# Prompt attention stage: transpose units issued in groups of two on the tensor and vector engines, with score slices, masks, weighing and block finishing moved to group boundaries

A Trainium2 kernel in raw Bass, reviewed for correctness before it was run.

## The reference

~~~python
import functools
import jax, jax.numpy as jnp
from jax import lax
import numpy as np
D_MODEL = 1024
BATCH = 1
SEQ = 2048
DEPTH = 1
DEC_BATCH = 8
DEC_SEQ = 4
PAST_LEN = 4096
PAGE_SIZE = 128
R_HEADS = 8
R_HEAD_DIM = 64
R_WIDTH = R_HEADS * R_HEAD_DIM
DECAY_RANK = 64
ICLR_RANK = 64
SHIFT_WIDTH = 3 * R_WIDTH + DECAY_RANK + ICLR_RANK
GN_EPS = 64e-5
A_HEADS = 8
A_KV_HEADS = 2
A_HEAD_DIM = 64
A_WIDTH = A_HEADS * A_HEAD_DIM
A_GROUP = A_HEADS // A_KV_HEADS
KV_WIDTH = A_KV_HEADS * A_HEAD_DIM
IDX_HEADS = 8
IDX_DIM = 32
TOPK_MAX = 256
Q_BLOCK = 128
PLE_DIM = 256
RMS_EPS = 1e-6
SPLITS = (SHIFT_WIDTH, R_WIDTH, A_WIDTH, KV_WIDTH, KV_WIDTH, IDX_HEADS * IDX_DIM, IDX_DIM, IDX_HEADS, A_WIDTH, D_MODEL, D_MODEL)
N_IN_COLS = SHIFT_WIDTH + R_WIDTH + 2 * A_WIDTH + 2 * KV_WIDTH + IDX_HEADS * IDX_DIM + IDX_DIM + IDX_HEADS + 2 * D_MODEL
kernel_name = "rwkv7_dsa_gated_hybrid_step"
def _split(z, sizes):
    out, start = [], 0
    for s in sizes:
        out.append(z[..., start:start + s])
        start += s
    return out
def rms_norm(x, g):
    xf = x.astype(jnp.float32)
    y = xf * lax.rsqrt(jnp.mean(xf * xf, axis=-1, keepdims=True) + RMS_EPS)
    return (y * g.astype(jnp.float32)).astype(x.dtype)
def rwkv7_scan(r, decay, k, v, kk, kka, s0):
    def step(s, inp):
        r_t, w_t, k_t, v_t, kk_t, kka_t = inp
        s_kk = jnp.einsum('bhvk,bhk->bhv', s, kk_t)
        s = s * w_t[:, :, None, :] - s_kk[..., None] * kka_t[:, :, None, :] + v_t[..., None] * k_t[:, :, None, :]
        return s, jnp.einsum('bhvk,bhk->bhv', s, r_t)
    xs = tuple(jnp.swapaxes(t, 0, 1) for t in (r, decay, k, v, kk, kka))
    s_final, ys = lax.scan(step, s0, xs)
    return jnp.swapaxes(ys, 0, 1), s_final
def rwkv7_branch(zs, zg, shift0, s0, mu_shift, w0, w2, a0, a2, k_k, k_a, r_k, lnx_g, lnx_b):
    f32 = jnp.float32
    B, T, _ = zs.shape
    prev = jnp.concatenate([shift0[:, None, :].astype(zs.dtype), zs[:, :-1]], axis=1)
    xs = zs + (prev - zs) * mu_shift
    r, k, v, zw, za = _split(xs, (R_WIDTH, R_WIDTH, R_WIDTH, DECAY_RANK, ICLR_RANK))
    w_log = -jax.nn.softplus(-(w0 + jnp.tanh(zw) @ w2).astype(f32)) - 0.5
    decay = jnp.exp(-jnp.exp(w_log))
    a = jax.nn.sigmoid((a0 + za @ a2).astype(f32))
    hd = lambda t: t.astype(f32).reshape(B, T, R_HEADS, R_HEAD_DIM)
    ph = lambda t: t.astype(f32).reshape(R_HEADS, R_HEAD_DIM)
    r, k, v, decay, a = hd(r), hd(k), hd(v), hd(decay), hd(a)
    kk = k * ph(k_k)
    kk = kk / jnp.maximum(jnp.sqrt(jnp.sum(kk * kk, axis=-1, keepdims=True)), 1e-12)
    k = k * (1.0 + (a - 1.0) * ph(k_a))
    y, s_final = rwkv7_scan(r, decay, k, v, kk, kk * a, s0.astype(f32))
    mean = jnp.mean(y, axis=-1, keepdims=True)
    var = jnp.mean(jnp.square(y - mean), axis=-1, keepdims=True)
    y = (y - mean) * lax.rsqrt(var + GN_EPS) * ph(lnx_g) + ph(lnx_b)
    y = y + jnp.sum(r * k * r_k.astype(f32), axis=-1, keepdims=True) * v
    y = y.reshape(B, T, R_WIDTH).astype(zs.dtype) * jax.nn.silu(zg)
    return y, s_final, zs[:, -1]
def _index_scores(qi, ki, wi):
    dots = jnp.einsum('bqhd,bsd->bqhs', qi.astype(jnp.float32), ki.astype(jnp.float32))
    return jnp.einsum('bqhs,bqh->bqs', jax.nn.relu(dots), wi.astype(jnp.float32))
def _sparse_attend(q, kv_sel, valid):
    B, Q = q.shape[:2]
    qg = q.astype(jnp.float32).reshape(B, Q, A_KV_HEADS, A_GROUP, A_HEAD_DIM)
    ks = kv_sel[:, :, :, 0].astype(jnp.float32)
    vs = kv_sel[:, :, :, 1].astype(jnp.float32)
    s = jnp.einsum('bqkgd,bqnkd->bqkgn', qg, ks) * (A_HEAD_DIM ** -0.5)
    s = jnp.where(valid[:, :, None, None, :], s, -jnp.inf)
    p = jax.nn.softmax(s, axis=-1)
    o = jnp.einsum('bqkgn,bqnkd->bqkgd', p, vs)
    return o.reshape(B, Q, A_WIDTH).astype(q.dtype)
def dsa_prompt(q, kv, qi, ki, wi):
    B, T = q.shape[:2]
    n_sel = min(TOPK_MAX, T // 4)
    key_pos = jnp.arange(T)
    bidx = jnp.arange(B)[:, None, None]
    def block(t0):
        qb = lax.dynamic_slice_in_dim(q, t0, Q_BLOCK, axis=1)
        qib = lax.dynamic_slice_in_dim(qi, t0, Q_BLOCK, axis=1)
        wib = lax.dynamic_slice_in_dim(wi, t0, Q_BLOCK, axis=1)
        q_pos = t0 + jnp.arange(Q_BLOCK)
        scores = _index_scores(qib, ki, wib)
        causal = key_pos[None, :] <= q_pos[:, None]
        _, sel = lax.top_k(jnp.where(causal[None], scores, -jnp.inf), n_sel)
        kv_sel = kv[bidx, sel]
        valid = sel <= q_pos[None, :, None]
        return _sparse_attend(qb, kv_sel, valid)
    out = lax.map(block, jnp.arange(0, T, Q_BLOCK))
    return jnp.moveaxis(out, 0, 1).reshape(B, T, A_WIDTH)
def dsa_sample(q, kv, qi, ki, wi, cache_kv, cache_idx_k, page_table):
    Bd, Tn = q.shape[:2]
    n_pages = page_table.shape[1]
    past = n_pages * PAGE_SIZE
    L = past + Tn
    n_sel = min(TOPK_MAX, L // 4)
    ki_past = cache_idx_k[page_table].reshape(Bd, past, IDX_DIM)
    ki_all = jnp.concatenate([ki_past.astype(ki.dtype), ki], axis=1)
    scores = _index_scores(qi, ki_all, wi)
    q_pos = past + jnp.arange(Tn)
    causal = jnp.arange(L)[None, :] <= q_pos[:, None]
    _, sel = lax.top_k(jnp.where(causal[None], scores, -jnp.inf), n_sel)
    bidx = jnp.arange(Bd)[:, None, None]
    sel_past = jnp.minimum(sel, past - 1)
    phys = page_table[bidx, sel_past // PAGE_SIZE]
    kv_past = cache_kv[phys, sel_past % PAGE_SIZE]
    kv_new = kv[bidx, jnp.clip(sel - past, 0, Tn - 1)]
    kv_sel = jnp.where((sel < past)[..., None, None, None], kv_past.astype(kv.dtype), kv_new)
    valid = sel <= q_pos[None, :, None]
    return _sparse_attend(q, kv_sel, valid)
def hybrid_layer(x, p, shift0, s0, attend, g_pre, w_in, mu_shift, w0, w2, a0, a2, k_k, k_a, r_k,
                 lnx_g, lnx_b, w_out_rwkv, w_out_dsa, w_out, g_post, w_ple, w_ple_gate):
    B, T, _ = x.shape
    h = rms_norm(x, g_pre)
    z = h @ w_in
    zs, zg_r, q, k, v, qi, ki, wi, zg_a, m_r, m_a = _split(z, SPLITS)
    y_r, s_new, shift_new = rwkv7_branch(zs, zg_r, shift0, s0, mu_shift, w0, w2, a0, a2,
                                         k_k, k_a, r_k, lnx_g, lnx_b)
    kv = jnp.stack([k.reshape(B, T, A_KV_HEADS, A_HEAD_DIM), v.reshape(B, T, A_KV_HEADS, A_HEAD_DIM)], axis=2)
    y_a = attend(q.reshape(B, T, A_HEADS, A_HEAD_DIM), kv, qi.reshape(B, T, IDX_HEADS, IDX_DIM), ki,
                 wi * ((IDX_HEADS * IDX_DIM) ** -0.5))
    y_a = y_a * jax.nn.silu(zg_a)
    merged = jax.nn.sigmoid(m_r) * (y_r @ w_out_rwkv) + jax.nn.sigmoid(m_a) * (y_a @ w_out_dsa)
    x = x + rms_norm(merged @ w_out, g_post)
    x = x + (p @ w_ple) * jax.nn.sigmoid(x @ w_ple_gate)
    return x, kv, ki, s_new, shift_new
def setup_inputs(seed: int = 0) -> dict:
    key = jax.random.key(seed)
    ks = jax.random.split(key, 32)
    f32 = jnp.float32
    nrm = lambda i, shape, scale: jax.random.normal(ks[i], shape, f32) * scale
    n_pages = PAST_LEN // PAGE_SIZE
    n_used = DEC_BATCH * n_pages
    n_phys = (n_used * 5) // 4
    perm = jax.random.permutation(ks[0], n_phys)
    page_table = perm[:n_used].reshape(DEC_BATCH, n_pages).astype(jnp.int32)
    return {
        'x_prompt': nrm(1, (BATCH, SEQ, D_MODEL), 1.0),
        'x_sample': nrm(2, (DEC_BATCH, DEC_SEQ, D_MODEL), 1.0),
        'p_prompt': nrm(3, (DEPTH, BATCH, SEQ, PLE_DIM), 1.0),
        'p_sample': nrm(4, (DEPTH, DEC_BATCH, DEC_SEQ, PLE_DIM), 1.0),
        'state_rwkv': nrm(5, (DEPTH, DEC_BATCH, R_HEADS, R_HEAD_DIM, R_HEAD_DIM), 0.5),
        'state_shift': nrm(6, (DEPTH, DEC_BATCH, SHIFT_WIDTH), 1.0),
        'cache_kv': nrm(7, (DEPTH, n_phys, PAGE_SIZE, 2, A_KV_HEADS, A_HEAD_DIM), 1.0),
        'cache_idx_k': nrm(8, (DEPTH, n_phys, PAGE_SIZE, IDX_DIM), 1.0),
        'page_table': page_table,
        'g_pre': 1.0 + nrm(9, (DEPTH, D_MODEL), 0.1),
        'w_in': nrm(10, (DEPTH, D_MODEL, N_IN_COLS), D_MODEL ** -0.5),
        'mu_shift': jax.random.uniform(ks[11], (DEPTH, SHIFT_WIDTH), f32),
        'w0': nrm(12, (DEPTH, R_WIDTH), 0.5),
        'w2': nrm(13, (DEPTH, DECAY_RANK, R_WIDTH), DECAY_RANK ** -0.5),
        'a0': nrm(14, (DEPTH, R_WIDTH), 0.1),
        'a2': nrm(15, (DEPTH, ICLR_RANK, R_WIDTH), ICLR_RANK ** -0.5),
        'k_k': 1.0 + nrm(16, (DEPTH, R_WIDTH), 0.1),
        'k_a': 1.0 + nrm(17, (DEPTH, R_WIDTH), 0.1),
        'r_k': nrm(18, (DEPTH, R_HEADS, R_HEAD_DIM), 0.1),
        'lnx_g': 1.0 + nrm(19, (DEPTH, R_WIDTH), 0.1),
        'lnx_b': nrm(20, (DEPTH, R_WIDTH), 0.01),
        'w_out_rwkv': nrm(21, (DEPTH, R_WIDTH, D_MODEL), R_WIDTH ** -0.5),
        'w_out_dsa': nrm(22, (DEPTH, A_WIDTH, D_MODEL), A_WIDTH ** -0.5),
        'w_out': nrm(23, (DEPTH, D_MODEL, D_MODEL), D_MODEL ** -0.5),
        'g_post': 1.0 + nrm(24, (DEPTH, D_MODEL), 0.1),
        'w_ple': nrm(25, (DEPTH, PLE_DIM, D_MODEL), PLE_DIM ** -0.5),
        'w_ple_gate': nrm(26, (DEPTH, D_MODEL, D_MODEL), D_MODEL ** -0.5),
    }
def reference(x_prompt, x_sample, p_prompt, p_sample, state_rwkv, state_shift, cache_kv, cache_idx_k,
              page_table, g_pre, w_in, mu_shift, w0, w2, a0, a2, k_k, k_a, r_k, lnx_g, lnx_b,
              w_out_rwkv, w_out_dsa, w_out, g_post, w_ple, w_ple_gate):
    yp, ys = x_prompt, x_sample
    bp = x_prompt.shape[0]
    kvp, ikp, srp, shp, kvs, iks, srs, shs = [], [], [], [], [], [], [], []
    for l in range(DEPTH):
        yp, kv_l, ik_l, s_l, sh_l = hybrid_layer(
            yp, p_prompt[l],
            jnp.zeros((bp, SHIFT_WIDTH), x_prompt.dtype),
            jnp.zeros((bp, R_HEADS, R_HEAD_DIM, R_HEAD_DIM), jnp.float32),
            dsa_prompt,
            g_pre[l], w_in[l], mu_shift[l], w0[l], w2[l], a0[l], a2[l], k_k[l], k_a[l], r_k[l],
            lnx_g[l], lnx_b[l], w_out_rwkv[l], w_out_dsa[l], w_out[l], g_post[l], w_ple[l], w_ple_gate[l])
        kvp.append(kv_l); ikp.append(ik_l); srp.append(s_l); shp.append(sh_l)
        attend_s = functools.partial(dsa_sample, cache_kv=cache_kv[l], cache_idx_k=cache_idx_k[l],
                                     page_table=page_table)
        ys, kv_l, ik_l, s_l, sh_l = hybrid_layer(
            ys, p_sample[l], state_shift[l], state_rwkv[l], attend_s,
            g_pre[l], w_in[l], mu_shift[l], w0[l], w2[l], a0[l], a2[l], k_k[l], k_a[l], r_k[l],
            lnx_g[l], lnx_b[l], w_out_rwkv[l], w_out_dsa[l], w_out[l], g_post[l], w_ple[l], w_ple_gate[l])
        kvs.append(kv_l); iks.append(ik_l); srs.append(s_l); shs.append(sh_l)
    return (yp, ys, jnp.stack(kvp), jnp.stack(ikp), jnp.stack(srp), jnp.stack(shp),
            jnp.stack(kvs), jnp.stack(iks), jnp.stack(srs), jnp.stack(shs))
_drawn_inputs = setup_inputs
def setup_inputs(seed=0):
    import zlib
    import numpy as np
    out = dict(_drawn_inputs(seed))
    spreads = {}
    factors = {'k_k': 2.72, 'lnx_b': 8.0}
    for name, (base, spread) in spreads.items():
        noise = np.random.default_rng([zlib.crc32(name.encode()), seed]).standard_normal(out[name].shape)
        drawn = base * np.exp(spread * noise) if base else spread * noise
        out[name] = __import__('jax').numpy.asarray(drawn.astype(out[name].dtype))
    for name, factor in factors.items():
        out[name] = (out[name] * factor).astype(out[name].dtype)
    return out
~~~

## The kernel before

This version passed the check below.

Parts that the change does not touch are left out, as marked.

~~~python
import concourse.bass as bass
import concourse.mybir as mybir
import numpy as np
from contextlib import ExitStack
F32 = mybir.dt.float32
BF16 = mybir.dt.bfloat16
I32 = mybir.dt.int32
U8 = mybir.dt.uint8
ALU = mybir.AluOpType
ACT = mybir.ActivationFunctionType
AX = mybir.AxisListType
D, T, PL = 1024, 2048, 256
SB, ST, PAST, PAGE = 8, 4, 4096, 128
NS = SB * ST
RH, HD, RW, SHIFT = 8, 64, 512, 1664
AH, KVH, G = 8, 2, 4
IH, ID = 8, 32
TOPK = 256
RMS_EPS, GN_EPS = 1e-6, 64e-5
P = 128
KD = D // P
NT = T // P
TG = T // 512
HT_W = T + NS
CG, CW = 5, HT_W // 5
CP = T - (CG - 1) * CW
Z_SHIFT, Z_GR, Z_Q, Z_K, Z_V, Z_QI, Z_KW, Z_GA, Z_MR, Z_MA, NB = 0, 13, 17, 21, 22, 23, 25, 26, 30, 38, 46
C_KW = Z_KW * P
C_GA = C_KW + ID + IH
# ... lines 30 to 35 left out
PR = {}
# ... lines 37 to 41 left out
NPAR = _row
L_S = PAST + ST
LQ = L_S // 4
QUARTERS = [(slice(NS * j, NS * j + NS), slice(LQ * j, LQ * j + LQ)) for j in range(4)]
LOW = -3.0e38
# ... lines 47 to 63 left out
class Stage:
# ... lines 65 to 74 left out
    def sb(self, name, shape, dt=F32):
        return self.ctx.enter_context(self.nc.sbuf_tensor(f"{self.name}_{name}", shape, dt))
    def ps(self, name, shape=(P, 512), dt=F32):
        return self.ctx.enter_context(self.nc.psum_tensor(f"{self.name}_{name}", list(shape), dt))
    def sem(self, name):
        self.used.append(self.nc.alloc_semaphore(f"{self.name}_{name}"))
# ... lines 81 to 87 left out
SCORE_W = score_slice(NT)
A_BLOCKS = tuple(range(Z_K, Z_K + 5))
B_BLOCKS = tuple(range(0, Z_K)) + tuple(range(Z_GA, NB))
NA, NBB = len(A_BLOCKS), len(B_BLOCKS)
B_STEPS = NBB * CG * KD
# ... lines 93 to 110 left out
def stage_front(nc, t, k, h_t, z_t, z_s, w_idx, w_idx_s, scores, part):
    NPG = PAST // PAGE
    NPH = t["cache_idx_k"].shape[1]
    with Stage(nc, "fro") as s:
# ... lines 115 to 161 left out
        wc = nc.dram_tensor("fro_w", [NS, IH], F32).ap()
# ... lines 163 to 169 left out
        KEY_BLOCKS = (Z_K, Z_V, Z_KW)
        WID = 2 * P + ID + IH
# ... lines 172 to 491 left out
        def _(dve):
# ... lines 493 to 618 left out
            chain.link(dve.tensor_scalar(need[:, :], count[:, :], -1.0, float(TOPK), ALU.mult, ALU.add))
            def mask(sc, n, th, left):
                chain.link(dve.tensor_scalar(tie[:, 0:n], sc, th, None, ALU.is_equal))
                chain.link(dve.tensor_tensor_scan(rank[:, 0:n], tie[:, 0:n], tie[:, 0:n], 0.0, ALU.add, ALU.max))
# ... lines 623 to 646 left out
class RwkvFeatures:
# ... lines 648 to 685 left out
    def square_sum(self, dve, it, ss):
        dve.wait_ge(self.f_ss, it + 1)
        dve.tensor_scalar(self.norm[:, :, :], ss, 1e-24, None, ALU.max).then_inc(self.f_max, 1)
    def mixed_key(self, dve, it):
        dve.wait_ge(self.f_mix2, it + 1)
# ... lines 691 to 696 left out
    def inverse_norm(self, dve, it):
        dve.wait_ge(self.f_sqrt, it + 1)
        dve.reciprocal(self.norm[:, :, :], self.norm[:, :, :]).then_inc(self.f_inv, 1)
    def unit_key(self, dve, it):
        dve.wait_ge(self.f_inv, it + 1)
# ... lines 702 to 752 left out
class GroupNorm:
    def __init__(self, s, k, m):
        self.k, self.m = k, m
        E = [P, 4, m]
# ... lines 757 to 769 left out
    def sum_squares(self, pe, it, out):
        pe.wait_ge(self.g_sq, it + 1)
        pe.matmul(out, self.k.heads[:, :], self.ysq[:, :, :].rearrange("p a c -> p (a c)"), start=True, stop=True)\
          .then_inc(self.g_vsum, 1)
    def half_tanh(self, act, it, zg):
        act.activation(self.gth[:, :, :], zg, ACT.Tanh, scale=0.5).then_inc(self.g_th, 1)
        act.wait_ge(self.g_th, it + 1)
        act.activation(self.gth[:, :, :], self.gth[:, :, :], ACT.Copy, scale=0.5).then_inc(self.g_half, 1)
# ... lines 778 to 780 left out
    def deviation(self, act, it, squares):
        act.wait_ge(self.g_vsum, it + 1)
        act.activation(self.mean[:, :, :], squares, ACT.Sqrt, bias=self.k.gn_eps[:, :], scale=1.0 / HD).then_inc(self.g_std, 1)
    def silu(self, dve, it, zg):
        dve.wait_ge(self.g_half, it + 1)
        dve.scalar_tensor_tensor(self.gate[:, :, :], self.gth[:, :, :], 0.5, zg, ALU.add, ALU.mult).then_inc(self.g_sil, 1)
    def centre(self, dve, it, sums):
        dve.wait_ge(self.g_msum, it + 1)
        dve.tensor_scalar(self.mean[:, :, :], sums, -1.0 / HD, None, ALU.mult).then_inc(self.g_mean, 1)
        dve.wait_ge(self.g_mean, it + 1)
        dve.tensor_tensor(self.y[:, :, :], self.y[:, :, :], self.mean[:, :, :], ALU.add).then_inc(self.g_cent, 1)
    def inverse(self, dve, it):
        dve.wait_ge(self.g_std, it + 1)
        dve.reciprocal(self.mean[:, :, :], self.mean[:, :, :]).then_inc(self.g_inv, 1)
    def add_bias(self, eng, it, bonus):
        eng.tensor_tensor(self.bias[:, :, :], bonus, self.par("lnx_b"), ALU.add).then_inc(self.g_bias, 1)
    def finish(self, eng, it, out):
        y = self.y[:, :, :]
        eng.wait_ge(self.g_inv, it + 1)
# ... lines 800 to 806 left out
        eng.wait_ge(self.g_sil, it + 1)
        eng.tensor_tensor(out, y, self.gate[:, :, :], ALU.mult).then_inc(self.g_out, 1)
def decay_half():
    return -0.5 * float(np.exp(-0.5))
def decay_half():
    return -0.5 * float(np.exp(-0.5))
def stage_rwkv(nc, t, k, z_t, y_t):
    C = 32
    NC = P // C
    BLK = 2 * NC
    with Stage(nc, "rwk") as s:
        E = [P, 4, P]
# ... lines 819 to 879 left out
        X_PARTS = (slice(0, 7), slice(7, 13))
# ... lines 881 to 895 left out
        HEADS = [(p, e) for p in range(4) for e in range(2)]
        ROUNDS = range(-3, NT + 1)
# ... lines 898 to 900 left out
        def _(sp):
            sp.dma_start(w2a2[0:64, :], t["w2"][0]).then_inc(loaded, 16)
            sp.dma_start(w2a2[64:P, :], t["a2"][0]).then_inc(loaded, 16)
            for m in range(NT + 4):
# ... lines 905 to 915 left out
                if e >= 0:
                    if e >= 2:
                        sp.wait_ge(gate_ok, e - 1)
                    sp.dma_start(zg[e % 2][:, :, :], g_rows[:, :, e * P + 1:e * P + 1 + P]).then_inc(zg_in[e % 2], 16)
            with nc.allow_non_contiguous_dma(reason="the last token's column"):
                sp.dma_start(t["shift_prompt"].rearrange("l b (j p) -> (l b j) p", p=P)[:, :, None],
# ... lines 922 to 928 left out
        def _(pool):
# ... lines 930 to 979 left out
            def put_out(e):
                pool.wait_ge(y2_ok, e + 1)
                pool.wait_ge(gate_ok, e + 1)
                if e:
                    pool.wait_ge(stored, 16 * e)
                pool.tensor_tensor(y_out[:, :, :], y_2[:, :, :], gate[:, :, :], ALU.mult).then_inc(y_out_ok, 1)
                pool.wait_ge(y_out_ok, e + 1)
                pool.dma_start(y_rows[:, :, e * P:e * P + P], y_out[:, :, :]).then_inc(stored, 16)
# ... lines 988 to 1015 left out
        def _(pe):
            def low_rank(m):
                pe.wait_ge(tanhed, m + 1)
                pe.wait_ge(mixed, 3 * m + 3)
                if m:
# ... lines 1021 to 1233 left out
        def _(act):
# ... lines 1235 to 1244 left out
            def squash(m):
                act.wait_ge(mixed, 3 * m + 3)
                if m:
                    act.wait_ge(lowed, m)
                act.activation(tza[:, :], xs[m % 2][0:64, 12, :], ACT.Tanh).then_inc(tanhed, 1)
            def raw_keys(m):
                act.wait_ge(mixed, 3 * m + 3)
# ... lines 1252 to 1340 left out
            def gate_tanh(e):
                act.wait_ge(zg_in[e % 2], 16 * (e // 2) + 16)
                if e:
                    act.wait_ge(gate_ok, e)
                act.activation(g_th[:, :, :], zg[e % 2][:, :, :], ACT.Tanh, scale=0.5).then_inc(gth_ok, 1)
            act.wait_ge(set_up, 1)
            for n in ROUNDS:
# ... lines 1348 to 1405 left out
        def _(dve):
# ... lines 1407 to 1442 left out
            def clamp(m):
                dve.wait_ge(k_summed, m + 1)
                if m:
                    dve.wait_ge(rnb_ok, m)
                dve.tensor_scalar(nrm[:, :], zz[:, 1, 0:8], 1e-24, None, ALU.max).then_inc(clamped, 1)
            def invert(m):
                dve.wait_ge(rooted, m + 1)
                dve.reciprocal(nrm[:, :], nrm[:, :]).then_inc(inverted, 1)
            def unit_key(m):
                dve.wait_ge(normed, m + 1)
# ... lines 1453 to 1475 left out
            def scaled_rows(m):
# ... lines 1477 to 1480 left out
                dve.tensor_tensor(a[:, :, :, 1, :], e_in[:, :, :, 1:C + 1], chunked(xs[m % 2][:, 0:4, :]), ALU.mult).then_inc(r_ok, 1)
            def mask(m):
                dve.wait_ge(grammed, m + 1)
                if m >= 2:
# ... lines 1485 to 1540 left out
            def invert_y(e):
                dve.wait_ge(dev_ok, e + 1)
                dve.reciprocal(y_var[:, :], y_var[:, :]).then_inc(idev_ok, 1)
            def normal_y(e):
                dve.wait_ge(idev_ok, e + 1)
# ... lines 1546 to 1555 left out
            def gate_y(e):
                dve.wait_ge(gth_ok, e + 1)
                if e:
                    dve.wait_ge(y_out_ok, e)
                dve.scalar_tensor_tensor(gate[:, :, :], g_th[:, :, :], 1.0, zg[e % 2][:, :, :], ALU.add, ALU.mult).then_inc(gate_ok, 1)
            for n in ROUNDS:
                loop, inverse, features, inputs, norm = there(n), there(n + 1), there(n + 2), there(n + 3), there(n - 1)
# ... lines 1563 to 1622 left out
class MergeWeights:
    def __init__(self, nc, t, ctx):
        def sb(name, shape):
            return ctx.enter_context(nc.sbuf_tensor(name, shape, F32, side="right"))
# ... lines 1627 to 1630 left out
        self.in_sbuf = nc.alloc_semaphore("weights_in_sbuf")
# ... lines 1632 to 1636 left out
def stage_merge(nc, t, k, z_t, z_s, y_t, y_s, weights):
    GROUPS = [(2 * g, 2 * g + 1) for g in range(7)] + [(14, NT), (15,)]
    SAMPLE = NT
    ORDER = [q for g in GROUPS for q in g]
    NG = len(GROUPS)
    W = 2 * P
    with Stage(nc, "mrg") as s:
# ... lines 1644 to 1776 left out
        def _(act):
# ... lines 1778 to 1790 left out
            for i, tile in enumerate(ORDER):
# ... lines 1792 to 1812 left out
                if i:
                    act.wait_ge(out_ok, i)
                act.activation(th[0:n, :], pg[0:n, :], ACT.Tanh, scale=0.5).then_inc(th_ok, 1)
        @block.vector
        def _(dve):
            def thanks(g):
                return sum(KD * (3 if SAMPLE in tiles else 1) for tiles in GROUPS[0:g])
            def merge(g, d):
# ... lines 1821 to 1824 left out
                if d == 0 and g >= 2:
                    dve.wait_ge(o_ok, sum(len(GROUPS[j]) for j in range(g - 1)))
                if e:
                    dve.wait_ge(m_ok, e)
# ... lines 1829 to 1834 left out
            def give(i):
                n = rows(ORDER[i])
                dve.wait_ge(th_ok, i + 1)
                dve.wait_ge(pw_ok, i + 1)
                dve.scalar_tensor_tensor(th[0:n, :], th[0:n, :], 1.0, pw[0:n, :], ALU.add, ALU.mult).then_inc(s_ok, 1)
                dve.wait_ge(s_ok, i + 1)
                if i:
                    dve.wait_ge(stored, 16 * i)
                dve.scalar_tensor_tensor(y[0:n, :], th[0:n, :], 0.5, x2[0:n, :], ALU.mult, ALU.add).then_inc(out_ok, 1)
            dve.wait_ge(weights.in_sbuf, 96)
            for d in range(KD):
                merge(0, d)
            for i, tile in enumerate(ORDER):
# ... lines 1848 to 1851 left out
                dve.wait_ge(rms_ok, i + 1)
                dve.reciprocal(rstd[0:n, 1:2], rstd[0:n, 0:1]).then_inc(inv_ok, 1)
                dve.wait_ge(inv_ok, i + 1)
                dve.tensor_scalar(ssq[0:n, 1:2], rstd[0:n, 1:2], 0.5, None, ALU.mult).then_inc(half, 1)
                dve.wait_ge(half, i + 1)
# ... lines 1857 to 1868 left out
def stage_rwkv_sample(nc, t, k, z_s, y_s, weights):
    with Stage(nc, "rws") as s:
        sc = nc.dram_tensor("rws_sc", [SB * RH, 6 * ST * HD], F32).ap()
        yc = nc.dram_tensor("rws_yc", [SB * RH, ST * HD], F32).ap()
# ... lines 1873 to 1926 left out
        E = [P, 32, HD]
# ... lines 1928 to 1942 left out
        def _(pe):
# ... lines 1944 to 1955 left out
            for i, (n, p, src) in enumerate(quantities()):
                if i >= 4:
                    pe.wait_ge(tok_ok, i - 3)
                pe.transpose(pb[0:NS, 512 * (i % 4):512 * (i % 4) + P], src, k.ident[:, :]).then_inc(turned, 1)
            pe.wait_ge(y_in, 16 * SB)
            for p in range(4):
# ... lines 1962 to 1966 left out
        def _(act):
# ... lines 1968 to 1971 left out
            for i, (n, p, _) in enumerate(quantities()):
                act.wait_ge(turned, i + 1)
                act.activation(tok[:, 2 * p:2 * p + 2, n, :],
                               pb[0:NS, 512 * (i % 4):512 * (i % 4) + P].rearrange("p (h c) -> p h c", h=2), ACT.Copy)\
# ... lines 1976 to 1981 left out
        def _(dve):
# ... lines 1983 to 1989 left out
            dve.tensor_copy(by_seq(cur[:, :, :]), z_s[:, 0:13, :, 1:5]).then_inc(packed, 1)
            dve.tensor_copy(by_seq(zg[:, :, :]), z_s[:, Z_GR:Z_GR + 4, :, 1:5]).then_inc(packed, 1)
            dve.tensor_copy(last_t[:, :, :], z_s[:, 0:13, :, 4:5].rearrange("p j b o -> p j (b o)")).then_inc(packed, 1)
            dve.wait_ge(packed, 4)
# ... lines 1994 to 2028 left out
def stage_sample_bias(nc, t, k, part, bias_t):
    NPG = PAST // PAGE
    with Stage(nc, "sbi") as s:
# ... lines 2032 to 2036 left out
        def _(pe):
            pe.wait_ge(joined, 1)
            for c in range(NPG + 1):
                n = P if c < NPG else ST
                last = pe.transpose(turn[0:n, c * NS:(c + 1) * NS], sc[:, c * P:c * P + n], k.ident[0:NS, 0:NS])
            last.then_inc(turned, 1)
        @block.vector
        def _(dve):
# ... lines 2045 to 2049 left out
            dve.sem_inc(joined, 1)
            dve.wait_ge(turned, 1)
            chain.mark(dve.tensor_copy(bias_t[:, 0:NPG, :], turn[:, 0:NPG * NS].rearrange("p (n c) -> p n c", c=NS)))
            chain.link(dve.tensor_copy(bias_t[0:ST, NPG, :], turn[0:ST, NPG * NS:(NPG + 1) * NS]))
def stage_sample_attend(nc, t, k, z_s, bias_t, y_s):
    NPG = PAST // PAGE
    NPH = t["cache_kv"].shape[1]
    NK = NPG + 1
    BUFS = 4
    with Stage(nc, "sat") as s:
        oc = nc.dram_tensor("sat_oc", [SB, NS, HD], F32).ap()
# ... lines 2061 to 2081 left out
        S = sem
        block = s.block()
        kv_rows = t["cache_kv"][0].rearrange("n p a h d -> n p (a h d)")
        def load_pages(eng, done, it, i, half):
            with eng.Fori(0, NPG // 8) as n:
                pages = [eng.value_load(table[0:1, bass.ds(it * (BUFS * NPG) + n * 4 + (i * NPG + half * (NPG // 2) + a), 1)],
                                        min_val=0, max_val=NPH - 1) for a in range(4)]
                for a, page in enumerate(pages):
                    eng.dma_start(kv[i][:, bass.ds(n * 4 + (half * (NPG // 2) + a), 1), :],
                                  kv_rows[bass.ds(page, 1), :, :].rearrange("o p c -> p o c")).then_inc(done, 16)
        @block.sync
        def _(sp):
# ... lines 2094 to 2117 left out
        def _(pe):
            pe.wait_ge(S["set_up"], 1)
            pe.wait_ge(vn_in, 16)
            with pe.Fori(0, SB // BUFS) as it:
                def turn(i):
                    b = it * BUFS + i
                    pe.wait_ge(kv_in[i], it * (8 * NPG) + 8 * NPG)
                    pe.wait_ge(kv_in2[i], it * (8 * NPG) + 8 * NPG)
                    for c in range(NPG // 4):
                        pe.wait_ge(S["copied"], b * (NPG // 4) + (c + 1))
                        o_ = 512 * (c % 2)
                        for a in range(4):
                            last = pe.transpose(ptr[:, o_ + a * P:o_ + (a + 1) * P], kv[i][:, 4 * c + a, 0:P], k.ident[:, :])
                        last.then_inc(S["turned"], 1)
                turn(0)
                for i in range(BUFS):
# ... lines 2134 to 2145 left out
                    pe.matmul(pm[:, 256:256 + NS], ones[0:NS, :], diag[:, :], start=True, stop=True).then_inc(S["topp"], 1)
                    pe.wait_ge(S["expd"], b + 2)
                    pe.wait_ge(S["o_ok"], b * 4 + 1)
                    for n in range(NPG):
                        pe.matmul(po[0:NS, 0:P], pt[:, n, :], kv[i][:, n, P:2 * P], start=(n == 0), stop=False)
                    pe.matmul(po[0:NS, 0:P], pt[0:ST, NPG, :], v_b[:, :], start=False, stop=True).then_inc(S["pvd"], 1)
                    pe.wait_ge(S["pvd"], b + 1)
                    pe.sem_inc(kv_free[i], 1)
# ... lines 2154 to 2160 left out
        def _(act):
            for sem_ in (S["copied"], S["copied"], S["expd"]):
                act.sem_inc(sem_, 1)
            with act.Fori(0, SB // BUFS) as it:
                for i in range(BUFS):
                    b = it * BUFS + i
                    act.wait_ge(S["scored"], b + (1 if i == 0 else 0))
                    for c in range(NPG // 4):
                        act.wait_ge(S["turned"], b * (NPG // 4) + (c + 1))
                        act.activation(kt[i % 2][:, 4 * c:4 * c + 4, :], ptr[:, 512 * (c % 2):512 * (c % 2) + 512]
                                       .rearrange("p (a c) -> p a c", a=4), ACT.Copy).then_inc(S["copied"], 1)
                    for e in ([i - 1] if i else []) + ([i] if i == BUFS - 1 else []):
                        act.wait_ge(S["cent"], it * BUFS + (e + 1))
                        act.activation(pt[:, :, :], sm[:, :, :], ACT.Exp, scale=float(HD ** -0.5)).then_inc(S["expd"], 1)
            act.wait_ge(S["set_up"], 1)
            act.activation(th[:, :, :], zg[:, :, :], ACT.Tanh, scale=0.5).then_inc(S["thd"], 1)
        @block.vector
        def _(dve):
# ... lines 2179 to 2198 left out
            with dve.Fori(0, SB) as b:
# ... lines 2200 to 2204 left out
                bb = bias_t[:, :, bass.ds(b * ST, ST)]
                dve.wait_ge(S["expd"], b + 1)
                dve.tensor_tensor(sm[:, 0:NPG, :].rearrange("p n (t h) -> p n t h", t=ST),
                                  ps[:, 0:NPG * NS].rearrange("p (n t h) -> p n t h", n=NPG, t=ST),
                                  bb[:, 0:NPG, :, None].to_broadcast([P, NPG, ST, AH]), ALU.add).then_inc(S["masked"], 1)
                dve.tensor_tensor(sm[0:ST, NPG, :].rearrange("p (t h) -> p t h", t=ST),
                                  ps[0:ST, 1024:1024 + NS].rearrange("p (t h) -> p t h", t=ST),
                                  bb[0:ST, NPG, :, None].to_broadcast([ST, ST, AH]), ALU.add).then_inc(S["masked"], 1)
                dve.wait_ge(S["masked"], b * 2 + 3)
                dve.tensor_reduce(mx[:, :], sm[:, :, :].rearrange("p n c -> p c n"), AX.X, ALU.max).then_inc(S["mxd"], 1)
                dve.wait_ge(S["mx_t"], b + 1)
                chain.link(dve.tensor_reduce(mrow[:, :], pm[0:NS, 0:P], AX.X, ALU.max))
# ... lines 2217 to 2219 left out
                dve.tensor_tensor(sm[:, :, :], sm[:, :, :], top[:, None, :].to_broadcast([P, NK, NS]), ALU.subtract)\
                   .then_inc(S["cent"], 1)
                dve.wait_ge(S["expd"], b + 2)
                dve.tensor_reduce(part[:, :], pt[:, :, :].rearrange("p n c -> p c n"), AX.X, ALU.add).then_inc(S["summed"], 1)
                dve.wait_ge(S["dend"], b + 1)
                chain.link(dve.reciprocal(inv[:, :], pd[0:NS, 0:1]))
# ... lines 2226 to 2260 left out
def stage_attend(nc, t, k, z_t, scores, y_t):
    with Stage(nc, "att") as s:
        AHEAD = 2
        pairs, slices, slice_no, units, first_unit, last_unit, by_vector = attend_plan()
        NP = len(pairs)
# ... lines 2266 to 2270 left out
        zg = [s.sb(f"zg{i}", [P, 4, P]) for i in range(2)]
        th, gate, gate2 = s.sb("th", [P, 4 * P]), s.sb("gate", [P, 4 * P]), s.sb("gate2", [P, 4 * P])
        y_out = [s.sb(f"y_out{i}", [P, 4, P]) for i in range(2)]
        seen = [[s.sb(f"seen{i}{e}", [P, T]) for e in range(2)] for i in range(3)]
        prob_t = [s.sb(f"prob_t{i}", [P, 512]) for i in range(4)]
        top = [s.sb(f"top{i}", [P, 2, TG]) for i in range(3)]
        most = [s.sb(f"most{i}", [P, 2]) for i in range(3)]
        shift = [s.sb(f"shift{i}", [P, 2]) for i in range(3)]
        total = [s.sb(f"total{i}", [P, AH]) for i in range(2)]
        inverse, inv_t = s.sb("inverse", [P, AH]), s.sb("inv_t", [AH, P])
        sel = s.sb("sel", [AH, 4, P])
        ps = [[s.ps(f"ps{i}{e}") for e in range(2)] for i in range(2)]
        pt = [s.ps(f"pt{i}") for i in range(2)]
        po = [s.ps(f"po{i}") for i in range(2)]
        kv_in, q_in, zg_in = s.sem("kv_in"), s.sems("q_in", 2), s.sems("zg_in", 2)
        scored, s_read, reduced, topped, expd = (s.sem(n) for n in ("scored", "s_read", "reduced", "topped", "expd"))
        turned, weighed, copied_v, copied_a = (s.sem(n) for n in ("turned", "weighed", "copied_v", "copied_a"))
        inv_ok, tanhed, gated, y_done, stored = s.sem("inv_ok"), s.sem("tanhed"), s.sem("gated"), s.sem("y_done"), s.sems("stored", 2)
        sel_step, sel_ok = s.sem("sel_step"), s.sem("sel_ok")
        block = s.block()
        scale = float(HD ** -0.5)
        q_rows = z_t[Z_Q:Z_Q + 4].rearrange("j (e d) c -> d (j e) c", e=2)
        g_rows = z_t[Z_GA:Z_GA + 4].rearrange("j (e d) c -> d (j e) c", e=2)
        y_rows = y_t[1].rearrange("j (e d) c -> d (j e) c", e=2)
        def slices_at(n, pos):
            if n + AHEAD >= NP:
                return []
            m = last_unit[n] - first_unit[n] + 1
            count = pairs[n + AHEAD][0] // 4 + 1
            return [sl for sl in range(count) if sl * m // count == pos]
        def blocks_of(n, u):
            b = pairs[n][0]
            return [kb for kb in (2 * u, 2 * u + 1) if kb <= b]
        @block.sync
        def _(sp):
            sp.dma_start(kt[:, :], z_t[Z_K, :, 1:1 + T]).then_inc(kv_in, 16)
            sp.dma_start(v[:, :, :], t["kv_prompt"].rearrange("l b (n p) a h d -> p (l b n) a (h d)", p=P)[:, :, 1, :])\
              .then_inc(kv_in, 16)
            for b in range(NT):
                cols = slice(b * P + 1, b * P + 1 + P)
                if b >= 2:
                    sp.wait_ge(scored, slice_no[4 * (b - 2) + 3, (b - 2) // 4] + 1)
                for e in range(2):
                    sp.dma_start(qt[b % 2][64 * e:64 * e + 64, :, :], q_rows[:, 4 * e:4 * e + 4, cols]).then_inc(q_in[b % 2], 16)
                if b >= 2:
                    sp.wait_ge(gated, b - 1)
                for e in range(2):
                    sp.dma_start(zg[b % 2][64 * e:64 * e + 64, :, :], g_rows[:, 4 * e:4 * e + 4, cols]).then_inc(zg_in[b % 2], 16)
        @block.gpsimd
        def _(pool):
            chain = Chain(pool, sel_step)
            chain.link(pool.memset(sel[:, :, :], 0.0))
            view = sel[:, :, :].rearrange("p h (v d) -> p h v d", v=2)
            pool.affine_select(out=view, in_=view, compare_op=ALU.not_equal, fill=1.0, base=0,
                               pattern=[[-1, 4], [-4, 2], [0, 64]], channel_multiplier=1).then_inc(sel_ok, 1)
            for b in range(NT):
                cols = slice(b * P, b * P + P)
                pool.wait_ge(y_done, b + 1)
                for e in range(2):
                    pool.dma_start(y_rows[:, 4 * e:4 * e + 4, cols], y_out[b % 2][64 * e:64 * e + 64, :, :]).then_inc(stored[b % 2], 16)
            for i in range(2):
                pool.wait_ge(stored[i], 32 * (NT // 2))
        @block.tensor
        def _(pe):
            def score(n, sl):
                b, hh = pairs[n]
                z = slice_no[n, sl]
# ... lines 2338 to 2347 left out
            def copied(i):
                pe.wait_ge(copied_v if by_vector[i] else copied_a, copy_no[i])
            def turn(i):
                _, n, u = units[i]
                if u == 0:
                    pe.wait_ge(expd, 2 * n + 2)
                for e in range(2):
                    for a, kb in enumerate(blocks_of(n, u)):
                        last = pe.transpose(pt[i % 2][:, 256 * e + P * a:256 * e + P * a + P], seen[n % 3][e][:, P * kb:P * kb + P],
                                            k.ident[:, :])
                last.then_inc(turned, 1)
            def flip(i):
                _, n, _ = units[i]
                pe.wait_ge(inv_ok, n // 4 + 1)
                pe.transpose(pt[i % 2][0:AH, 0:P], inverse[:, :], k.ident[:, :]).then_inc(turned, 1)
            def spread(i, flipped):
                copied(flipped)
                for hh in range(4):
                    last = pe.matmul(pt[i % 2][:, P * hh:P * hh + P], sel[:, hh, :], inv_t[:, :], start=True, stop=True)
                last.then_inc(turned, 1)
            def weigh(i):
                _, n, u = units[i]
                b, hh = pairs[n]
                copied(i)
                if hh == 0 and u == 0 and b >= 2:
                    pe.wait_ge(y_done, b - 1)
                for a, kb in enumerate(blocks_of(n, u)):
                    for e in range(2):
                        last = pe.matmul(po[b % 2][64 * e:64 * e + 64, P * hh:P * hh + P], v[:, kb, 64 * e:64 * e + 64],
                                         prob_t[i % 4][:, 256 * e + P * a:256 * e + P * a + P], start=(kb == 0), stop=(kb == b))
                last.then_inc(weighed, 1)
            pe.wait_ge(kv_in, 32)
            pe.wait_ge(sel_ok, 1)
            for n in range(AHEAD):
                score(n, 0)
            flipped = 0
            for n in range(NP):
                for i in range(first_unit[n], last_unit[n] + 1):
                    kind = units[i][0]
                    if i >= 2:
                        copied(i - 2)
                    if kind == "turn":
                        turn(i)
                    elif kind == "flip":
                        flip(i)
                        flipped = i
                    else:
                        spread(i, flipped)
                    for sl in slices_at(n, i - first_unit[n]):
                        score(n + AHEAD, sl)
                    if i and units[i - 1][0] == "turn":
                        weigh(i - 1)
            weigh(len(units) - 1) if units[-1][0] == "turn" else None
        def room_in_prob_t(eng, i):
            if i >= 4 and units[i - 4][0] == "turn":
                eng.wait_ge(weighed, turn_no[i - 4])
        def halves(ap, i):
            _, n, u = units[i]
            return ap.rearrange("p (e c) -> p e c", e=2)[:, :, 0:P * len(blocks_of(n, u))]
        @block.scalar
        def _(act):
            def exp(n):
                b, hh = pairs[n]
                act.wait_ge(topped, n + 1)
                if hh == 0 and b >= 2:
                    act.wait_ge(inv_ok, b - 1)
                for e in range(2):
                    row = seen[n % 3][e][:, 0:P * (b + 1)]
                    act.activation(row, row, ACT.Exp, bias=shift[n % 3][:, e:e + 1], scale=scale,
                                   accum_out=total[b % 2][:, 4 * e + hh:4 * e + hh + 1]).then_inc(expd, 1)
            exp(0)
            for n in range(NP):
                b, hh = pairs[n]
                if n + 1 < NP:
                    exp(n + 1)
                if hh == 0:
                    act.wait_ge(zg_in[b % 2], 32 * (b // 2) + 32)
                    if b:
                        act.wait_ge(gated, b)
                    act.activation(th[:, :], zg[b % 2][:, :, :].rearrange("p a c -> p (a c)"), ACT.Tanh, scale=0.5).then_inc(tanhed, 1)
                for i in range(first_unit[n], last_unit[n] + 1):
                    if not by_vector[i]:
                        act.wait_ge(turned, i + 1)
                        room_in_prob_t(act, i)
                        act.activation(halves(prob_t[i % 4][:, :], i), halves(pt[i % 2][:, :], i), ACT.Copy).then_inc(copied_a, 1)
        @block.vector
        def _(dve):
            def mask(n, sl):
                b, _ = pairs[n]
                z = slice_no[n, sl]
                width = slices[z][2]
                dve.wait_ge(scored, z + 1)
                if sl == 0 and n >= 3:
                    dve.wait_ge(turned, last_unit[n - 3] + 1)
                c = score_slice(b) + 512 * sl
                for e in range(2):
                    dve.tensor_tensor_reduce(seen[n % 3][e][:, 512 * sl:512 * sl + width], ps[z % 2][e][:, 0:width],
                                             scores[:, c:c + width], 1.0, -3.4e38, ALU.add, ALU.max,
                                             accum_out=top[n % 3][:, e, sl:sl + 1]).then_inc(s_read, 1)
                if sl < b // 4:
                    return
                dve.wait_ge(s_read, 2 * z + 2)
                dve.tensor_reduce(most[n % 3][:, :], top[n % 3][:, :, 0:sl + 1], AX.X, ALU.max).then_inc(reduced, 1)
                dve.wait_ge(reduced, n + 1)
                dve.tensor_scalar(shift[n % 3][:, :], most[n % 3][:, :], -scale, None, ALU.mult).then_inc(topped, 1)
            def finish(b):
                dve.wait_ge(weighed, turn_no[last_unit[4 * b + 3]])
                dve.wait_ge(copied_v, max(copy_no[i] for i in range(first_unit[4 * b + 3], last_unit[4 * b + 3] + 1)
                                          if units[i][0] == "spread"))
                if b >= 2:
                    dve.wait_ge(stored[b % 2], 32 * (b // 2))
                dve.scalar_tensor_tensor(y_out[b % 2][:, :, :].rearrange("p a c -> p (a c)"), po[b % 2][:, :], 0.5, gate2[:, :],
                                         ALU.mult, ALU.mult).then_inc(y_done, 1)
            for n in range(AHEAD):
                mask(n, 0)
            for n in range(NP):
                b, hh = pairs[n]
                if hh == 3:
                    dve.wait_ge(expd, 2 * n + 2)
                    dve.reciprocal(inverse[:, :], total[b % 2][:, :]).then_inc(inv_ok, 1)
                if hh == 1:
                    dve.wait_ge(tanhed, b + 1)
                    dve.scalar_tensor_tensor(gate[:, :], th[:, :], 1.0, zg[b % 2][:, :, :].rearrange("p a c -> p (a c)"),
                                             ALU.add, ALU.mult).then_inc(gated, 1)
                for i in range(first_unit[n], last_unit[n] + 1):
                    kind = units[i][0]
                    if by_vector[i]:
                        dve.wait_ge(turned, i + 1)
                    if kind == "flip":
                        dve.tensor_copy(inv_t[:, :], pt[i % 2][0:AH, 0:P]).then_inc(copied_v, 1)
                    elif kind == "spread":
                        dve.wait_ge(gated, b + 1)
                        dve.tensor_tensor(gate2[:, :], pt[i % 2][:, :], gate[:, :], ALU.mult).then_inc(copied_v, 1)
                    elif by_vector[i]:
                        room_in_prob_t(dve, i)
                        dve.tensor_copy(halves(prob_t[i % 4][:, :], i), halves(pt[i % 2][:, :], i)).then_inc(copied_v, 1)
                    for sl in slices_at(n, i - first_unit[n]):
                        mask(n + AHEAD, sl)
                    if i == first_unit[n] and hh == 0 and b:
                        finish(b - 1)
            finish(NT - 1)
class Constants:
    pass
def build(nc, t):
    z_t = nc.dram_tensor("z_t", [NB, P, T + 1], F32).ap()
    y_t = nc.dram_tensor("y_t", [2, 4, P, T], F32).ap()
    with ExitStack() as ctx:
        k = Constants()
        def const(name, shape, dt=F32):
            return ctx.enter_context(nc.sbuf_tensor(name, shape, dt))
        k.ident, k.identb, k.heads = const("ident", [P, P]), const("identb", [P, P], BF16), const("heads", [P, P])
        k.causal = const("causal", [P, 896], BF16)
        k.m_lt, k.m_le, k.m_gt = const("m_lt", [P, P]), const("m_le", [P, P]), const("m_gt", [P, P])
        k.s_lt, k.s_le, k.s_gt = const("s_lt", [P, P]), const("s_le", [P, P]), const("s_gt", [P, P])
        k.chunk_start = const("chunk_start", [P, 512])
        k.eps, k.gn_eps = const("eps", [P, 1]), const("gn_eps", [P, 1])
        k.param, k.one_ka = const("param", [P, NPAR]), const("one_ka", [P, 4])
        w_idx, w_idx_s = const("w_idx", [P, NT * IH]), const("w_idx_s", [NS, IH])
        z_s = const("z_s", [P, NB, SB, ST + 1])
        y_s = const("y_s0", [P, 4, NS]), const("y_s1", [P, 4, NS])
        model, wide = ExitStack(), ExitStack()
        h_t = model.enter_context(nc.sbuf_tensor("h_t", [P, KD, HT_W], F32, side="right"))
        part = wide.enter_context(nc.sbuf_tensor("part", [P, LQ], F32))
        scores = wide.enter_context(nc.sbuf_tensor("scores", [P, SCORE_W], F32))
        stage_front(nc, t, k, h_t, z_t, z_s, w_idx, w_idx_s, scores, part)
        model.close()
        with nc.sbuf_tensor("bias_t", [P, PAST // PAGE + 1, NS], F32, side="right") as bias_t:
            stage_sample_bias(nc, t, k, part, bias_t)
            stage_attend(nc, t, k, z_t, scores, y_t)
            wide.close()
            stage_sample_attend(nc, t, k, z_s, bias_t, y_s)
# ... lines 2519 to 2522 left out
INS = ["x_prompt", "x_sample", "p_prompt", "p_sample", "state_rwkv", "state_shift", "cache_kv", "cache_idx_k",
       "page_table", "g_pre", "w_in", "mu_shift", "w0", "w2", "a0", "a2", "k_k", "k_a", "r_k", "lnx_g", "lnx_b",
       "w_out_rwkv", "w_out_dsa", "w_out", "g_post", "w_ple", "w_ple_gate"]
OUTS = [("y_prompt", (1, T, D)), ("y_sample", (SB, ST, D)), ("kv_prompt", (1, 1, T, 2, KVH, HD)),
# ... lines 2527 to 2529 left out
def kernel(**inputs):
# ... lines 2531 to 2536 left out
    for name in INS:
        a = np.ascontiguousarray(inputs[name])
        arrays[f"in_{name}"] = a
        t[name] = nc.dram_tensor(f"in_{name}", a.shape, mb.dt.from_np(a.dtype), kind="ExternalInput").ap()
    for name, shape in OUTS:
        t[name] = nc.dram_tensor(f"out_{name}", shape, mb.dt.from_np(np.dtype("float32")), kind="ExternalOutput").ap()
# ... lines 2543 to 2546 left out
~~~

## The change

The attention loop over transpose units is regrouped so that the tensor engine issues two units back to back, then the score slices that belong beside them, then the value matmuls of the previous group. The vector engine follows the same order: two copies out of PSUM, then the masks of those slices, then any block whose weighing is already well behind. Each engine should then wait less on the unit just issued, with no change to buffers, semaphores or arithmetic.

~~~diff
--- before.py
+++ after.py
@@ -2297,8 +2297,10 @@
                 return []
             m = last_unit[n] - first_unit[n] + 1
             count = pairs[n + AHEAD][0] // 4 + 1
             return [sl for sl in range(count) if sl * m // count == pos]
+        def slices_beside(group):
+            return [(units[i][1] + AHEAD, sl) for i in group for sl in slices_at(units[i][1], i - first_unit[units[i][1]])]
         def blocks_of(n, u):
             b = pairs[n][0]
             return [kb for kb in (2 * u, 2 * u + 1) if kb <= b]
         @block.sync
@@ -2380,10 +2382,11 @@
             pe.wait_ge(sel_ok, 1)
             for n in range(AHEAD):
                 score(n, 0)
             flipped = 0
-            for n in range(NP):
-                for i in range(first_unit[n], last_unit[n] + 1):
+            for first in range(0, len(units), 2):
+                group = [i for i in (first, first + 1) if i < len(units)]
+                for i in group:
                     kind = units[i][0]
                     if i >= 2:
                         copied(i - 2)
                     if kind == "turn":
@@ -2392,13 +2395,16 @@
                         flip(i)
                         flipped = i
                     else:
                         spread(i, flipped)
-                    for sl in slices_at(n, i - first_unit[n]):
-                        score(n + AHEAD, sl)
-                    if i and units[i - 1][0] == "turn":
-                        weigh(i - 1)
-            weigh(len(units) - 1) if units[-1][0] == "turn" else None
+                for n, sl in slices_beside(group):
+                    score(n, sl)
+                for i in (first - 2, first - 1):
+                    if i >= 0 and units[i][0] == "turn":
+                        weigh(i)
+            for i in group:
+                if units[i][0] == "turn":
+                    weigh(i)
         def room_in_prob_t(eng, i):
             if i >= 4 and units[i - 4][0] == "turn":
                 eng.wait_ge(weighed, turn_no[i - 4])
         def halves(ap, i):
@@ -2457,36 +2463,45 @@
                 if b >= 2:
                     dve.wait_ge(stored[b % 2], 32 * (b // 2))
                 dve.scalar_tensor_tensor(y_out[b % 2][:, :, :].rearrange("p a c -> p (a c)"), po[b % 2][:, :], 0.5, gate2[:, :],
                                          ALU.mult, ALU.mult).then_inc(y_done, 1)
+            def copy(i):
+                _, n, _ = units[i]
+                b, hh = pairs[n]
+                if i == first_unit[n]:
+                    if hh == 3:
+                        dve.wait_ge(expd, 2 * n + 2)
+                        dve.reciprocal(inverse[:, :], total[b % 2][:, :]).then_inc(inv_ok, 1)
+                    if hh == 1:
+                        dve.wait_ge(tanhed, b + 1)
+                        dve.scalar_tensor_tensor(gate[:, :], th[:, :], 1.0, zg[b % 2][:, :, :].rearrange("p a c -> p (a c)"),
+                                                 ALU.add, ALU.mult).then_inc(gated, 1)
+                kind = units[i][0]
+                if by_vector[i]:
+                    dve.wait_ge(turned, i + 1)
+                if kind == "flip":
+                    dve.tensor_copy(inv_t[:, :], pt[i % 2][0:AH, 0:P]).then_inc(copied_v, 1)
+                elif kind == "spread":
+                    dve.wait_ge(gated, b + 1)
+                    dve.tensor_tensor(gate2[:, :], pt[i % 2][:, :], gate[:, :], ALU.mult).then_inc(copied_v, 1)
+                elif by_vector[i]:
+                    room_in_prob_t(dve, i)
+                    dve.tensor_copy(halves(prob_t[i % 4][:, :], i), halves(pt[i % 2][:, :], i)).then_inc(copied_v, 1)
             for n in range(AHEAD):
                 mask(n, 0)
-            for n in range(NP):
-                b, hh = pairs[n]
-                if hh == 3:
-                    dve.wait_ge(expd, 2 * n + 2)
-                    dve.reciprocal(inverse[:, :], total[b % 2][:, :]).then_inc(inv_ok, 1)
-                if hh == 1:
-                    dve.wait_ge(tanhed, b + 1)
-                    dve.scalar_tensor_tensor(gate[:, :], th[:, :], 1.0, zg[b % 2][:, :, :].rearrange("p a c -> p (a c)"),
-                                             ALU.add, ALU.mult).then_inc(gated, 1)
-                for i in range(first_unit[n], last_unit[n] + 1):
-                    kind = units[i][0]
-                    if by_vector[i]:
-                        dve.wait_ge(turned, i + 1)
-                    if kind == "flip":
-                        dve.tensor_copy(inv_t[:, :], pt[i % 2][0:AH, 0:P]).then_inc(copied_v, 1)
-                    elif kind == "spread":
-                        dve.wait_ge(gated, b + 1)
-                        dve.tensor_tensor(gate2[:, :], pt[i % 2][:, :], gate[:, :], ALU.mult).then_inc(copied_v, 1)
-                    elif by_vector[i]:
-                        room_in_prob_t(dve, i)
-                        dve.tensor_copy(halves(prob_t[i % 4][:, :], i), halves(pt[i % 2][:, :], i)).then_inc(copied_v, 1)
-                    for sl in slices_at(n, i - first_unit[n]):
-                        mask(n + AHEAD, sl)
-                    if i == first_unit[n] and hh == 0 and b:
-                        finish(b - 1)
-            finish(NT - 1)
+            done = 0
+            for first in range(0, len(units), 2):
+                group = [i for i in (first, first + 1) if i < len(units)]
+                for i in group:
+                    copy(i)
+                for n, sl in slices_beside(group):
+                    mask(n, sl)
+                while done < NT - 1 and max(first_unit[4 * done + 4] + 2, 0) <= first:
+                    finish(done)
+                    done += 1
+            while done < NT:
+                finish(done)
+                done += 1
 class Constants:
     pass
 def build(nc, t):
     z_t = nc.dram_tensor("z_t", [NB, P, T + 1], F32).ap()
~~~

## The check

The check is the build for the chip, then a run in the instruction-level simulator with its race detector on. The run must end, and the outputs must be finite and agree with the reference within bounds. The ways it can end:

A. it passes
B. a data race: two accesses to the same memory (SBUF, PSUM or DRAM) that nothing orders, a PSUM bank conflict among them
C. a semaphore race: a wait that different increments can meet, or an increment or clear that is not ordered with a wait and can change what the wait sees
D. deadlock or hang: instructions wait on each other for ever, whether the build finds the cycle, the simulator stops, or the run times out
E. NaN or inf turns up in an output or on the way
F. wrong values: finite, but they differ from the reference by more than the check allows
G. a read of memory that was never written or still holds another tile's data, or an access out of bounds
H. the build refuses the kernel: no space, an operand or instruction that the hardware rules do not allow, or a check of the builder such as low-precision accumulation
I. the chip stops the program with an error

## The review, before the run

The plan function is hidden, so its shape is inferred. A pair of block b has b//2+1 turn units, from `blocks_of`. Pair 4b+3 also holds one flip and one spread. A block then has 4(b//2+1)+2 units, always even: blocks start at units 0, 6, 12, 22, 32, and there are 320 units in all. No group straddles two blocks, and the last group is full.

**`pt` banks.** Each unit still starts with `copied(i - 2)`, so both units of a group wait for the copies of the previous group. If flip and spread share a group, `copied(flipped)` needs only the vector's `copy(flip)`. That copy waits for `turned >= i+1`, which the flip has already given. The reciprocal behind `inv_ok` runs in `copy(first_unit[n])`, before any wait on `turned`.

**`prob_t`, four slots.** `copy(i)` waits for `weighed >= turn_no[i-4]`. Unit i-4 is weighed at the end of the preceding tensor group, so the wait can be met. Weighing stays in ascending order, so `turn_no` still counts correctly. Where unit i-4 is a flip or spread, the slot's last user is i-8. Its weighing precedes `turn(i)` in tensor program order, and the Trainium skill's TensorE page says matmuls start and end in order. The old version relied on the same edge.

**Exp, mask and copy cycle.** The scalar engine runs `exp(n+1)` before copying pair n. That exp needs the last mask of pair n+1, which sits beside pair n-1. If the last unit of n-1 shares a group with the first unit of n, the mask now follows both copies. The tensor engine needs `exp(n)` and `copied(fu-2)` (fu being `first_unit[n]`) before issuing those scores, and both come from earlier pairs. If the scalar engine owns the second copy, the vector skips it without waiting for `turned`. `exp(n)` needs masks beside pair n-2, whose units end at least two before `first_unit[n]`, hence in an earlier group. No cycle closes.

**First groups by hand.** Units 0 and 1 need `expd` 2 and 4, fed by the prologue masks. `copy(1)` waits for `tanhed >= 1`, which follows `exp(1)`. Scores z=2 and 3 reuse banks whose masks are done. Unit 3 opens pair 3. Its reciprocal needs `exp(3)`, which needs `mask(3,0)` from group 0.

**`seen` and `ps`.** `mask(n+3,0)` in a straddling group waits for `turned >= last_unit[n]+1`, already issued. `slices_beside` keeps slice order, and both engines use the same list. Every slice is emitted once, because `sl * m // count` stays below m.

**`po` and `y_done`.** For the next block's start F, `weigh(F-1)` happens in tensor group F, and `finish` runs at the end of vector group F+2. The weighing of block b waits for `y_done >= b-1`. That finish comes at F_{b-1}+2, before F_b because a block has at least six units. The final group is weighed after the loop, and `finish(NT-1)` follows the vector loop. Accumulation order within `po` is unchanged.

**`gate2`: least trusted.** It is a single buffer, and `finish` now runs later. The tightest case is block 1: `finish(0)` runs at the end of group 8, after `copy(9)`. Unit 9 opens pair 7, so the flip cannot come earlier and the spread is unit 10 at the soonest, in the next group. It clears by one unit, thanks to the even block sizes.

**`gate`.** In blocks 1 to 5 the next gate can be written before the previous `finish` has waited on the spread's `copied_v`. The spread read it earlier on the same in-order vector queue, so this is write-after-read only. The old code had the same relation on `gate2`, between `finish(b)` and spread b+1, and passed. Read-after-write still goes through `wait_ge(gated, b + 1)` and `copied_v`.

**Other buffers.** `zg`, `th`, `total`, `inverse`, `inv_t` and `y_out` keep their waits. Shapes, initialisation and numerics are untouched. Increment totals per semaphore are the same.

Chances: A 90%, B 3%, C 1%, D 3%, E 0.5%, F 1%, G 0.5%, H 0.5%, I 0.5%.

Forecast: A

## The result

The version failed with a data race.

~~~text
RaceCondition: Single-core race (core 0)
WRITE(att_gate) without proper synchronization with prior op READ(att_gate) which is DVE instruction #1582, but this WRITE is only synchronized with DVE instructions through #1581.
Prior Instruction I-15461 : DVE TensorTensor wait:S[att_gated]>=1 out=[dt.float32@att_gate2_set:[[512, 128], [1, 512]]] in=[dt.float32@att_pt1_set:[[512, 128], [1, 512]], dt.float32@att_gate_set:[[512, 128], [1, 512]]] op=AluOpType.mult  update:S[att_copied_v]++1
Current Instruction I-15466 : DVE TensorScalarPtr wait:S[att_tanhed]>=2 out=[dt.float32@att_gate_set:[[512, 128], [1, 512]]] in=[dt.float32@att_th_set:[[512, 128], [1, 512]], 1, dt.float32@att_zg1_set:[[512, 128], [1, 512]]] op0=AluOpType.add reverse0=False op1=AluOpType.mult reverse1=False apply_transpose=False is_tensor_scalar_addr=False is_scalar_tensor_tensor=True is_tensor_tensor_scan=False negate_second_output=False  update:S[att_gated]++1
~~~

## The repair

A later version passed the same check. Against the failing version:

~~~diff
--- before.py
+++ after.py
@@ -2450,35 +2450,38 @@
                     dve.tensor_tensor_reduce(seen[n % 3][e][:, 512 * sl:512 * sl + width], ps[z % 2][e][:, 0:width],
                                              scores[:, c:c + width], 1.0, -3.4e38, ALU.add, ALU.max,
                                              accum_out=top[n % 3][:, e, sl:sl + 1]).then_inc(s_read, 1)
                 if sl < b // 4:
                     return
                 dve.wait_ge(s_read, 2 * z + 2)
                 dve.tensor_reduce(most[n % 3][:, :], top[n % 3][:, :, 0:sl + 1], AX.X, ALU.max).then_inc(reduced, 1)
                 dve.wait_ge(reduced, n + 1)
                 dve.tensor_scalar(shift[n % 3][:, :], most[n % 3][:, :], -scale, None, ALU.mult).then_inc(topped, 1)
+            def spread_of(b):
+                return max(copy_no[i] for i in range(first_unit[4 * b + 3], last_unit[4 * b + 3] + 1) if units[i][0] == "spread")
             def finish(b):
                 dve.wait_ge(weighed, turn_no[last_unit[4 * b + 3]])
-                dve.wait_ge(copied_v, max(copy_no[i] for i in range(first_unit[4 * b + 3], last_unit[4 * b + 3] + 1)
-                                          if units[i][0] == "spread"))
+                dve.wait_ge(copied_v, spread_of(b))
                 if b >= 2:
                     dve.wait_ge(stored[b % 2], 32 * (b // 2))
                 dve.scalar_tensor_tensor(y_out[b % 2][:, :, :].rearrange("p a c -> p (a c)"), po[b % 2][:, :], 0.5, gate2[:, :],
                                          ALU.mult, ALU.mult).then_inc(y_done, 1)
             def copy(i):
                 _, n, _ = units[i]
                 b, hh = pairs[n]
                 if i == first_unit[n]:
                     if hh == 3:
                         dve.wait_ge(expd, 2 * n + 2)
                         dve.reciprocal(inverse[:, :], total[b % 2][:, :]).then_inc(inv_ok, 1)
                     if hh == 1:
                         dve.wait_ge(tanhed, b + 1)
+                        if b:
+                            dve.wait_ge(copied_v, spread_of(b - 1))
                         dve.scalar_tensor_tensor(gate[:, :], th[:, :], 1.0, zg[b % 2][:, :, :].rearrange("p a c -> p (a c)"),
                                                  ALU.add, ALU.mult).then_inc(gated, 1)
                 kind = units[i][0]
                 if by_vector[i]:
                     dve.wait_ge(turned, i + 1)
                 if kind == "flip":
                     dve.tensor_copy(inv_t[:, :], pt[i % 2][0:AH, 0:P]).then_inc(copied_v, 1)
                 elif kind == "spread":
                     dve.wait_ge(gated, b + 1)
~~~

## Which parts matter

Each of these was run through the same check:

- only the part of the repair at lines 2459 to 2462 (from `def finish(b):`) of the failing version: failed with a data race, as before

## Why

The fault is an unordered write-after-read on the single buffer `gate`, with both accesses on the vector engine.

**The two accesses.** The prior instruction waits for `S[att_gated]>=1`, so it is block 0's spread: `dve.tensor_tensor(gate2[:, :], pt[i % 2][:, :], gate[:, :], ALU.mult)`. The current one waits for `S[att_tanhed]>=2`, so it is block 1's gate write at `hh == 1`.

**Counting the units.** Blocks 0 and 1 have one turn unit per pair, and the last pair of a block adds a flip and a spread. Block 0 therefore holds units 0 to 5. The spread must follow the flip, and the message puts it in `att_pt1`, an odd unit. It is unit 5. Block 1 opens at unit 6, and pair 5, which writes `gate`, opens at unit 7.

**Before the change.** After unit 6 the vector engine ran `mask(6, 0)` and then `finish(0)`, and only then reached pair 5's gate write. `finish(0)` waits on `copied_v` for the spread. `mask(6, 0)` also waits on `s_read` and `reduced`, which vector instructions later than the spread raise.

**After the change.** Group (6, 7) runs `copy(6)` and `copy(7)` first. The gate write is at the head of `copy(7)`, while `mask(6, 0)` comes after both copies. `finish(0)` must wait for `first` to reach `first_unit[4] + 2` = 8. Group (4, 5) holds no mask, because pair 3's only slice sits beside unit 3. No vector wait that covers the spread is left between it and the gate write.

The tensor engine offers no path in time. `turn(6)` waits for the copy of unit 4, and `turn(7)` for that of unit 5. `copy(7)` can look at `turned` only after it has written `gate`. `tanhed` brings what the scalar engine has waited for: `act.wait_ge(gated, b)`, which speaks of block 0's gate write, and the `topped` wait of `exp(5)`, met by `mask(5, 0)` in group (2, 3). Both are earlier than the spread. This agrees with the message: the write is ordered through #1581, one short of the spread at #1582. If the flip is unit 4 and the count leaves out bare waits, #1581 is its copy, known through the spread's own wait on `turned`. The plan that fixes the flip's place is left out.

**The repair.** What removes the race is `dve.wait_ge(copied_v, spread_of(b - 1))` under `if b:`, before the gate write. The spread itself increments `copied_v`, so the wait is true ordering on the reader's completion, not a way round the checker. It cannot hang on a later instruction, since the spread is earlier in the same vector queue.

Moving the maximum into `spread_of` and calling it from `finish` changes no wait. The partial run, covering the lines from `def finish(b):`, failed with a data race as before. That leaves the wait inside `copy` as the part that matters. `spread_of` only supplies its value.

**Not settled.** The message names one race. By the unit arithmetic, blocks 2 to 5 also write `gate` before the previous `finish`. There, however, a mask with `s_read` and `reduced` waits falls between the spread and the write. If a wait on a later vector instruction covers all earlier ones, as "through #1581" suggests, only block 1 is exposed. A wait added for block 1 alone was not run.

## On a chip

Harm on a chip is not shown. The Trainium skill's VectorE page reports stale data for a same-engine read-after-write without a semaphore, but gives no measurement of a write-after-read. Here both instructions sit in one in-order queue and walk the same 512 columns of `gate` in the same order, so the later write would have to overtake the earlier read.

## The review in hindsight

The review found the very pair of accesses and let it go. It wrote: "In blocks 1 to 5 the next gate can be written before the previous `finish` has waited on the spread's `copied_v`." It closed this with "The spread read it earlier on the same in-order vector queue, so this is write-after-read only."

Two things were assumed there. The first is that queue order satisfies the check for a write-after-read. The kernel gave a warning but not an answer: the vector engine waits on its own `copied_v` in `finish`, and on its own `s_read` and `reduced` in `mask`. Those waits guard read-after-write, and show that queue order is not taken for completion there.

The second is the comfort taken from a precedent: "The old code had the same relation on `gate2`, between `finish(b)` and spread b+1, and passed." The relation was not the same. Between `finish(0)` and block 1's spread the old order runs `mask(7, 0)`, whose `dve.wait_ge(s_read, 2 * z + 2)` is met by vector instructions issued after `finish(0)`. Listing the vector instructions between units 5 and 7 in the new order would have shown at most `copy(6)` and no such wait.

The `gate2` paragraph, named as least trusted, was worked out in units. The same working for `gate` stopped at the late `finish` and did not look for another wait between the two accesses. The work on `prob_t`, the `pt` banks and deadlock is not contradicted by the reported failure.

## What to carry to other kernels

When a change reorders work on one engine, list for each single buffer the last read and the next write, and name the wait between them that covers the read. In-order issue on one engine did not satisfy this race detector, even for a write-after-read. A wait put there for another purpose, such as the one in `finish` or in a mask, may be the only ordering a buffer has, so moving it needs the same care as deleting it. A precedent that passed counts only once the waits between its two accesses have been found.
